# A change to a kernel

A Trainium2 kernel in raw Bass. Each change is traced through the code before it is run; then its result is given, and at the end why.

## The inputs

From the reference program:

~~~python
D_MODEL = 1024
BATCH = 1
SEQ = 2048
DEPTH = 1
D_LRU = D_MODEL // 2
D_CM = D_MODEL - D_LRU
D_MIX = D_LRU + D_CM
LRU_HEADS = 8
LRU_HEAD_DIM = D_LRU // LRU_HEADS
CM_GROUPS = 8
CONV_SHORT = 4
CONV_LONG = 31
LRU_C = 8.0
D_FF = ((8 * D_MODEL + 3 * 256 - 1) // (3 * 256)) * 256
D_IN = 2 * D_LRU + 2 * D_CM
EPS = 1e-6
kernel_name = "hymba_style_rglru_conformer_hybrid"
_drawn_inputs = setup_inputs
def setup_inputs(seed: int = 0) -> dict:
    key = jax.random.key(seed)
    ks = jax.random.split(key, 24)
    f32 = jnp.float32
    def nrm(k, shape, fan_in, scale=1.0):
        return jax.random.normal(k, shape, f32) * (scale * fan_in ** -0.5)
    def gain(k, shape):
        return 1.0 + 0.05 * jax.random.normal(k, shape, f32)
    def bias(k, shape):
        return 0.02 * jax.random.normal(k, shape, f32)
    u = jax.random.uniform(ks[9], (DEPTH, D_LRU), f32, 0.9, 0.999)
    a0 = u ** (1.0 / LRU_C)
    lru_lambda = jnp.log(a0) - jnp.log1p(-a0)
    return {
        "x": jax.random.normal(ks[0], (BATCH, SEQ, D_MODEL), f32),
        "norm_mix": gain(ks[1], (DEPTH, D_MODEL)),
        "w_in": nrm(ks[2], (DEPTH, D_MODEL, D_IN), D_MODEL),
        "conv4_w": nrm(ks[3], (DEPTH, CONV_SHORT, D_LRU), CONV_SHORT),
        "conv4_b": bias(ks[4], (DEPTH, D_LRU)),
        "gate_a_w": nrm(ks[5], (DEPTH, LRU_HEADS, LRU_HEAD_DIM, LRU_HEAD_DIM), LRU_HEAD_DIM),
        "gate_a_b": bias(ks[6], (DEPTH, D_LRU)),
        "gate_x_w": nrm(ks[7], (DEPTH, LRU_HEADS, LRU_HEAD_DIM, LRU_HEAD_DIM), LRU_HEAD_DIM),
        "gate_x_b": bias(ks[8], (DEPTH, D_LRU)),
        "lru_lambda": lru_lambda,
        "dw31_w": nrm(ks[10], (DEPTH, CONV_LONG, D_CM), CONV_LONG),
        "dw31_b": bias(ks[11], (DEPTH, D_CM)),
        "cm_ln_g": gain(ks[12], (DEPTH, D_CM)),
        "cm_ln_b": bias(ks[13], (DEPTH, D_CM)),
        "out_norm_lru": gain(ks[14], (DEPTH, D_LRU)),
        "out_norm_cm": gain(ks[15], (DEPTH, D_CM)),
        "w_out": nrm(ks[16], (DEPTH, D_MIX, D_MODEL), D_MIX, 0.5),
        "norm_ffn": gain(ks[17], (DEPTH, D_MODEL)),
        "w_gate": nrm(ks[18], (DEPTH, D_MODEL, D_FF), D_MODEL),
        "w_up": nrm(ks[19], (DEPTH, D_MODEL, D_FF), D_MODEL),
        "w_down": nrm(ks[20], (DEPTH, D_FF, D_MODEL), D_FF, 0.5),
        "norm_final": gain(ks[21], (D_MODEL,)),
    }
def setup_inputs(seed=0):
    import zlib
    import numpy as np
    out = dict(_drawn_inputs(seed))
    spreads = {}
    factors = {'gate_a_b': 8.0,
     'gate_x_b': 8.0,
     'dw31_b': 4.316,
     'cm_ln_g': 2.988,
     'cm_ln_b': 8.0,
     'out_norm_lru': 4.092,
     'out_norm_cm': 3.473,
     'norm_ffn': 3.088}
    for name, (base, spread) in spreads.items():
        noise = np.random.default_rng([zlib.crc32(name.encode()), seed]).standard_normal(out[name].shape)
        drawn = base * np.exp(spread * noise) if base else spread * noise
        out[name] = __import__('jax').numpy.asarray(drawn.astype(out[name].dtype))
    for name, factor in factors.items():
        out[name] = (out[name] * factor).astype(out[name].dtype)
    return out
~~~

## The kernel

This version passes the check below. Parts that the changes do not touch are left out, as marked.

~~~python
from contextlib import ExitStack
import concourse.bass as bass
from concourse import mybir
ALU = mybir.AluOpType
ACT = mybir.ActivationFunctionType
F32 = mybir.dt.float32
F32R = mybir.dt.float32r
BF16 = mybir.dt.bfloat16
P = 128
TILE = 512
KIB = 1024
EPS = 1e-6
LRU_C = 8.0
SCRATCH = 1024
def hybrid_block(nc, x, norm_mix, w_in, conv4_w, conv4_b, gate_a_w, gate_a_b, gate_x_w, gate_x_b,
                 lru_lambda, dw31_w, dw31_b, cm_ln_g, cm_ln_b, out_norm_lru, out_norm_cm,
                 w_out, norm_ffn, w_gate, w_up, w_down, norm_final, out):
    S, D = x.shape[1], x.shape[2]
    CH = conv4_b.shape[1]
    NJ = CH // P
    KD = D // P
# ... lines 22 to 24 left out
    HALF = 2 * TILE
    NH = S // HALF
    NS = HALF // TILE
    NT = S // P
    TPH = HALF // P
    UNITS = NH * NJ
    PPAIRS = 2 * UNITS
    FI = F // P // 2
    WOQ = KD // 2
# ... lines 34 to 39 left out
    w_out_r = w_out.rearrange("a (k p) n -> p (a k) n", p=P)
    w_gate_r = w_gate.rearrange("a (k p) n -> p (a k) n", p=P)
    w_up_r = w_up.rearrange("a (k p) n -> p (a k) n", p=P)
    w_down_r = w_down.rearrange("a (k p) n -> p (a k) n", p=P)
    R_DW, R_DWB = 0, TAPS31
    R_C4 = R_DWB + 1
    R_C4B = R_C4 + TAPS4
    R_BA, R_BX, R_LAM, R_LNG, R_LNB, R_ONL, R_ONC = range(R_C4B + 1, R_C4B + 8)
# ... lines 48 to 53 stand in the diff
    x2_scr = nc.dram_tensor("x2_scr", [NT, P, D], F32).ap()
    with ExitStack() as ctx:
        base = (nc.sbuf_base + 63) // 64 * 64
        def at(name, shape, dt, offset):
            return nc.alloc_sbuf_tensor_at(name, shape, dt, offset=base + offset)
        def sem(name):
            return ctx.enter_context(nc.semaphore(name))
        h_hi = at("h_hi", [P, KD, HALF], F32R, 0)
        h_lo = at("h_lo", [P, KD, HALF], F32R, 32 * KIB)
        wo_hi = at("wo_hi", [P, KD, D], F32R, 0)
        wo_lo = at("wo_lo", [P, KD, D], F32R, 32 * KIB)
# ... lines 65 to 78 left out
        f_raw = [at(f"f_raw{s}", [P, 2, HALF], F32, o * KIB) for s, o in enumerate((136, 160))]
        f_hi = [at(f"f_hi{s}", [P, 2, HALF], F32R, o * KIB) for s, o in enumerate((120, 0))]
        f_lo = [at(f"f_lo{s}", [P, 2, HALF], F32R, o * KIB) for s, o in enumerate((64, 80))]
        wd_raw = [at(f"wd_raw{s}", [P, 2, D], F32, o * KIB) for s, o in enumerate((184, 208))]
# ... lines 83 to 88 left out
        w_hi = [at(f"w_hi{s}", [P, 2, KD, P], F32R, (64 + 16 * s) * KIB) for s in range(2)]
        w_lo = [at(f"w_lo{s}", [P, 2, KD, P], F32R, (72 + 16 * s) * KIB) for s in range(2)]
# ... lines 91 to 97 left out
        w_raw = [at(f"w_raw{s}", [P, 2, KD, P], F32, (128 + 8 * s) * KIB) for s in range(2)]
        h2t = [at(f"h2t{s}", [P, KD, P], F32, (136 + 4 * s) * KIB) for s in range(2)]
        uw = at("uw", [P, HALF], F32, 144 * KIB)
        su = at("su", [P, HALF], F32, 148 * KIB)
# ... lines 102 to 110 stand in the diff
        glu = [at(f"glu{s}", [P, HALF + 32], F32, 184 * KIB + 4224 * (1 + s)) for s in range(2)]
        row = [at(f"row{n}", [P, D], F32, (168 + 4 * n) * KIB) for n in range(4)]
        nd = [at(f"nd{m}", [P, NJ, TILE], F32, o * KIB) for m, o in enumerate((168, 64, 144, 64))]
        nrs = [at(f"nrs{m}", [P, TILE], F32, o * KIB) for m, o in enumerate((176, 88, 94, 88))]
# ... lines 115 to 143 left out
        ps = [ctx.enter_context(nc.psum_tensor(f"ps{b}", [P, TILE], F32)) for b in range(4)]
        acc = ctx.enter_context(nc.psum_tensor("acc", [P, HALF], F32))
        ps += [acc[:, 0:TILE], acc[:, TILE:HALF]]
        ps += [ctx.enter_context(nc.psum_tensor(f"ps{b}", [P, TILE], F32)) for b in (6, 7)]
        ps = [b[:, :] for b in ps]
# ... lines 149 to 154 left out
        s_part = sem("par_transposed")
        s_parc = sem("par_copied")
# ... lines 157 to 165 left out
        s_aux_done = [sem(f"aux_done{b}") for b in range(2)]
        s_rr = sem("r_ready")
        s_w = [sem(f"w_loaded{s}") for s in range(2)]
        s_whi = sem("w_hi_ready")
# ... lines 170 to 175 stand in the diff
        s_two = sem("two_minus_p_ready")
        s_conv4 = sem("conv4_done")
# ... lines 178 to 191 left out
        s_fin = sem("unit_final")
        s_dst = [sem(f"d_stored{s}") for s in range(2)]
        s_yst = [sem(f"y_stored{s}") for s in range(2)]
# ... lines 195 to 197 left out
        s_dc = sem("centred")
# ... lines 199 to 208 left out
        s_rsts = sem("rms_cm_read")
        s_rms = sem("rms_ready")
        s_yswst = [sem(f"swish_stored{m}") for m in range(S // TILE)]
        s_yl = [sem(f"y_loaded{s}") for s in range(2)]
        s_yhi = sem("y_hi_ready")
        s_ylo = sem("y_lo_ready")
        s_out = [sem(f"out_bank_done{b}") for b in range(4)]
# ... lines 216 to 221 left out
        s_h2st = [sem(f"h2_stored{n}") for n in range(2)]
# ... lines 223 to 229 stand in the diff
        s_mraw = [sem(f"matrix_loaded{b}") for b in range(2)]
# ... lines 231 to 239 left out
        s_fst = [sem(f"f_stored{n}") for n in range(4)]
# ... lines 241 to 248 stand in the diff
        s_wdlo = sem("wd_lo_ready")
# ... lines 250 to 256 left out
        MATS = NH * MH
# ... lines 258 to 268 stand in the diff
        GATES_REST = (0, 0, 5)
        NORM_BETWEEN = (0, 1, 2)
# ... lines 271 to 280 left out
        def aux_g(u, st):
            return (TPH if u < NJ - 1 else NT) + NS * u + st
        FOLDS = [(0, "mean"), (0, "lru"), (0, "var"), (1, "var"), (1, "cm")]
        FOLDS += [(2, "mean"), (2, "var"), (2, "lru"), (3, "mean"), (2, "cm"), (3, "var"), (3, "lru"), (3, "cm")]
# ... lines 285 to 291 stand in the diff
        block = ctx.enter_context(nc.Block())
        @block.sync
        def _(sp_):
            def load_pair_from(q, a, b):
                sp_.dma_start(w_raw[q % 2][:, 0], a).then_inc(s_w[q % 2], 16)
                sp_.dma_start(w_raw[q % 2][:, 1], b).then_inc(s_w[q % 2], 16)
# ... lines 298 to 308 left out
            def store_d(u):
                h, j = divmod(u, NJ)
                sp_.wait_ge(s_conv31, u + 1)
                sp_.dma_start(d_scr[j, :, h * HALF:(h + 1) * HALF], dst[u % 2][:, :]).then_inc(s_dst[u % 2], 16)
            def store_y(u):
                h, j = divmod(u, NJ)
                sp_.wait_ge(s_fin, u + 1)
                sp_.dma_start(y_scr[j, :, h * HALF:(h + 1) * HALF], gel[u % 2][:, :]).then_inc(s_yst[u % 2], 16)
# ... lines 317 to 335 left out
            def load_norm(m):
                cols = slice(m * TILE, (m + 1) * TILE)
                sp_.dma_start(nd[m][:, :, :], d_scr[:, :, cols].rearrange("j p s -> p j s")).then_inc(s_nld[m], 16)
                sp_.dma_start(ny[m][:, :, :], y_scr[:, :, cols].rearrange("j p s -> p j s")).then_inc(s_nld[m], 16)
            def store_swish(m):
                cols = slice(m * TILE, (m + 1) * TILE)
                sp_.wait_ge(s_ysw, NJ * (m + 1))
                sp_.dma_start(d_scr[:, :, cols].rearrange("j p s -> p j s"), nd[m][:, :, :]).then_inc(s_yswst[m], 16)
            def units_stored(n):
# ... lines 345 to 361 stand in the diff
                cols = slice(w * P, (w + 1) * P)
                sp_.dma_start(y_raw[yb(w)][:, 0:NJ], y_scr[:, :, cols].rearrange("j p s -> p j s")).then_inc(s_yl[w % 2], 16)
                sp_.dma_start(y_raw[yb(w)][:, NJ:KD], d_scr[:, :, cols].rearrange("j p s -> p j s")).then_inc(s_yl[w % 2], 16)
            def load_residual(w):
                if w >= 4:
                    sp_.wait_ge(s_x2st[w % 2], 16 * ((w - 4) // 2 + 1))
                sp_.dma_start(row[w % 4][:, :], xr[w]).then_inc(s_xr[w % 4], 16)
# ... lines 369 to 377 left out
            def load_matrix(m, i=None):
# ... lines 379 to 381 left out
                if i is None:
                    cols = [slice(m // 2 % FI * 2 * P + n * P, m // 2 % FI * 2 * P + (n + 1) * P) for n in range(2)]
                else:
                    cols = [bass.ds(i * (2 * P) + n * P, P) for n in range(2)]
                for n, (k, c) in enumerate(((hi, 0), (lo, 0), (hi, 1), (lo, 1))):
                    sp_.dma_start(m_raw[b][:, n], source[:, k, cols[c]]).then_inc(s_mraw[b], 16)
# ... lines 388 to 431 stand in the diff
            for w in range(NT):
                for m, first in NORM_STEP.items():
                    if w == first + 4:
                        store_swish(m)
                        sp_.wait_ge(s_yswst[m], 16)
                        sp_.wait_ge(s_rm2, m + 1)
                        sp_.wait_ge(s_rm1, m + 1)
                if 2 <= w < NT - 2:
                    load_y(w + 2)
                if w == 3:
                    sp_.wait_ge(s_rm2, 2)
                    sp_.wait_ge(s_rm1, 2)
                    load_norm(3)
                if 1 <= w < NT - 1:
# ... lines 446 to 480 left out
            for h in range(NH):
# ... lines 482 to 494 left out
                with sp_.Fori(QUADS[-1] + 2 if h == 0 else 0, FI - 1) as i:
                    next_matrices(h, i, i)
                    store_f(h, bass.ds(i, 1), i)
                if h + 1 < NH:
                    next_matrices(h, FI - 1, FI - 1)
# ... lines 500 to 517 stand in the diff
                store_f(h, FI - 1, FI - 1)
# ... lines 519 to 528 stand in the diff
# ... lines 529 to 553 left out
        def _(pool):
# ... lines 555 to 611 left out
            def scan_input(u):
                pool.wait_ge(s_root, u + 1)
                pool.wait_ge(s_ic, u + 1)
                g.tensor_tensor(su[:, :], su[:, :], cv[u % 2][:, :], ALU.mult).then_inc(s_sic, 1)
            def fold(m, what):
                into = ny[m] if what == "lru" else nsq[m]
                source = nd[m] if what == "mean" else into
                pool.wait_ge(*{"mean": (s_nld[m], 32), "lru": (s_sqy, m + 1), "var": (s_sq, m + 1),
                               "cm": (s_sq2, m + 1)}[what])
# ... lines 621 to 626 stand in the diff
                    fold(0, "mean")
                if u == N0 + 1:
                    fold(0, "lru")
                    fold(0, "var")
                if 2 * u + 2 < PPAIRS:
                    split_lo(2 * u + 2)
                if u >= 1:
# ... lines 634 to 639 stand in the diff
                pool.wait_ge(s_chi, u + 1)
                g.tensor_tensor(c_lo[:, :], cv[u % 2][:, :], f32(c_hi[:, :]), ALU.subtract).then_inc(s_clo, 1)
                if 2 * u + 3 < PPAIRS:
# ... lines 643 to 660 stand in the diff
            output(UNITS - 1)
            fold(1, "cm")
            for w in range(3, NT):
                y_lo_part(w)
                for m, first in NORM_STEP.items():
                    if w == {2: 3, 3: 5}[m]:
                        fold(m, "mean")
                    if w - first == 2:
                        fold(m, "var")
                        fold(m, "lru")
                    if w - first == 4:
                        fold(m, "cm")
# ... lines 673 to 738 left out
        def _(act):
            a = nc.scalar
            steps = [0]
            def step(ins):
                steps[0] += 1
                ins.then_inc(s_act, 1)
                act.wait_ge(s_act, steps[0])
# ... lines 746 to 764 left out
            def squares_lru(m):
                act.wait_ge(s_nld[m], 32)
                a.activation(ny[m][:, :, :], ny[m][:, :, :], ACT.Square).then_inc(s_sqy, 1)
            def squares_cm(m):
                act.wait_ge(s_dc, m + 1)
                a.activation(nsq[m][:, :, :], nd[m][:, :, :], ACT.Square).then_inc(s_sq, 1)
# ... lines 771 to 858 left out
            def two_minus(u):
                act.wait_ge(s_p, u + 1)
                a.activation(su[:, :], uw[:, :], ACT.Identity, scale=-1.0, bias=two[:, 0:1]).then_inc(s_two, 1)
            def root(u):
                act.wait_ge(s_q, u + 1)
                a.activation(su[:, :], su[:, :], ACT.Sqrt).then_inc(s_root, 1)
                a.activation(uw[:, :], uw[:, :], ACT.Identity, scale=-1.0, bias=1.0).then_inc(s_a, 1)
            def c_split(u):
                act.wait_ge(s_conv4, u + 1)
# ... lines 868 to 873 stand in the diff
# ... lines 874 to 885 left out
            for u in range(UNITS):
# ... lines 887 to 893 left out
# ... lines 894 to 901 stand in the diff
# ... lines 902 to 904 left out
# ... lines 905 to 911 stand in the diff
# ... lines 912 to 914 left out
                if u == NJ - 1:
# ... lines 916 to 928 stand in the diff
                if u == N0 + 1:
                    norm_std(0, 7)
# ... lines 931 to 970 stand in the diff
                    a.copy(h2t[w % 2][:, 4 * b:4 * b + 4], ps[6 + b].rearrange("p (k s) -> p k s", k=4)
                           ).then_inc(s_h2c, 1)
# ... lines 973 to 979 left out
            def raw_hi(m, b, count):
                act.wait_ge(s_mraw[b], 64 * count)
                a.copy(b_hi[b][:, :, :, :], m_raw[b][:, 0:3]).then_inc(s_mhi, 1)
            def sums_hi(m, b):
                act.wait_ge(s_t, 4 * m + 4)
                a.copy(t_hi[b][:, :, :, :], t_sum[b][:, :, :, :]).then_inc(s_mhi, 1)
            for w in range(NT):
                if w == 1:
                    norm_swish(1)
                if 2 <= w < NT - 1:
                    y_split(w + 1)
                for m, first in NORM_STEP.items():
                    if w - first == 1:
                        squares_lru(m)
                        squares_cm(m)
                    if w - first == 2:
                        norm_std(m, 5)
                    if w - first == 3:
                        norm_rms_lru(m, 5)
                        norm_swish(m)
                    if w - first == 4:
                        norm_rms_cm(m, 5)
                if w == 3:
                    norm_rms_cm(1, 5)
                if w == NT - 1:
                    row_std(w)
                if w >= 1 and w < NT - 1:
                    h2_copy(w - 1)
                if w < NT - 1:
                    row_std(w)
                if w == LOAD_AT + 3:
                    act.wait_ge(s_a0, 64)
                    a_high(0)
# ... lines 1013 to 1015 left out
            act.wait_ge(s_out[3], NT)
# ... lines 1017 to 1037 left out
            def copy_p5(m, i, b, first=False):
# ... lines 1039 to 1043 left out
                a.copy(p5s[:, :], BANK_Z).then_inc(s_copy, 1)
            def copy_u2(m, i, b, first=False):
# ... lines 1046 to 1048 left out
                elif not first:
# ... lines 1050 to 1056 stand in the diff
                    act.wait_ge(s_pr[6], m)
# ... lines 1058 to 1083 left out
            def up_block(m, i, first=False, ends=None):
# ... lines 1085 to 1096 left out
                    chunks_hi(0, 0, 1, (s_pr[0], MATS), (s_pr[1], MATS))
# ... lines 1098 to 1107 stand in the diff
            gate_block(0, 0, first=True, starts=0)
# ... lines 1109 to 1140 left out
        def _(dve):
            v = nc.vector
            steps = [0]
            def step(ins):
                steps[0] += 1
                ins.then_inc(s_dve, 1)
                dve.wait_ge(s_dve, steps[0])
# ... lines 1148 to 1206 left out
            def norm_scale(m):
                dve.wait_ge(s_nstd, m + 1)
                step(v.reciprocal(nrs[m][:, :], nrs[m][:, :]))
                dve.wait_ge(s_sq, m + 1)
                v.tensor_tensor(nd[m][:, :, :], nd[m][:, :, :], nrs[m][:, None, :].broadcast_to([P, NJ, TILE]),
                                ALU.mult).then_inc(s_dn, 1)
# ... lines 1213 to 1216 left out
            def scan(u):
# ... lines 1218 to 1223 left out
                v.tensor_tensor_scan(cv[s][:, :], uw[:, :], su[:, :], 0.0 if h == 0 else hl[:, j:j + 1],
                                     ALU.mult, ALU.add).then_inc(s_h, 1)
# ... lines 1226 to 1240 stand in the diff
                if w % 4 == 0:
# ... lines 1242 to 1244 left out
                for group in range(2):
                    for dh in range(2):
                        e = 2 * group + dh
                        cols = slice(dh * TILE, (dh + 1) * TILE)
# ... lines 1249 to 1254 left out
            def conv31(u):
# ... lines 1256 to 1258 left out
                for k in range(TAPS31):
# ... lines 1260 to 1270 left out
                    if u == UNITS - 1 and place == ROW0_AT:
                        norm_rms(0)
# ... lines 1273 to 1280 stand in the diff
                    if k == 0:
                        dve.wait_ge(s_glu, (NS + 1) * (u + 1))
                        if u >= 1:
                            dve.wait_ge(s_conv31, u)
                        ins = v.tensor_scalar(acc[:, :], t[:, 0:HALF], col(j, R_DW), col(j, R_DWB), ALU.mult, ALU.add)
# ... lines 1286 to 1314 left out
            def weight_sum(m, b, n, loaded=None):
# ... lines 1316 to 1321 left out
                in0, in1 = ((raw[:, 3], raw[:, 1]), (raw[:, 2], raw[:, 3]), (raw[:, 2], t[:, 0]),
                            (raw[:, 0], t[:, 1]))[n]
                v.tensor_tensor(into, in0, in1, ALU.subtract).then_inc(s_t, 1)
            for w in range(NT):
                if w:
                    add_row(w)
                if w == 0:
                    norm_scale(1)
                dve.wait_ge(s_std2, w + 1)
                step(v.reciprocal(rstd[:, w:w + 1], rstd[:, w:w + 1]))
                if w == 0:
                    dve.wait_ge(s_gmix, 32)
# ... lines 1334 to 1336 left out
                v.scalar_tensor_tensor(out=hn[w % 2][:, :], in0=row[w % 4][:, :], scalar=rstd[:, w:w + 1],
                                       in1=g_row[:, :], op0=ALU.mult, op1=ALU.mult).then_inc(s_hn, 1)
# ... lines 1339 to 1418 left out
            DOWN = (2, 3, 6, 7, 4, 5, 0, 1)
# ... lines 1420 to 1443 left out
        def _(pe):
            def product(bank, lhs, rhs, chunks, start=True, stop=True, before=None, more=False):
                for n, c in enumerate(chunks):
                    if before:
                        before(c)
                    first, last = start and n == 0, stop and n == len(chunks) - 1
                    pe.matmul(bank, lhs[0](c), rhs[0](c), start=first, stop=False, skip_group_check=more)
                    pe.matmul(bank, lhs[0](c), rhs[1](c), start=False, stop=False, skip_group_check=more)
                    mm = pe.matmul(bank, lhs[1](c), rhs[0](c), start=False, stop=last, skip_group_check=more)
                return mm
# ... lines 1454 to 1473 left out
            def free_aux(b, use):
                turned = sum(aux_x(g) < use for g in range(NT))
                gates = sum(aux_g(u, st) < use for u in range(UNITS) for st in range(NS))
                if turned:
                    pe.wait_ge(s_hlo, 2 * (turned - 1) + b + 1)
                if gates:
                    pe.wait_ge(s_rr if b == 0 else s_ir, gates)
# ... lines 1481 to 1500 left out
            def norm_mean(m, bank):
                norm_rows(m, "mean", bank, s_mean)
# ... lines 1503 to 1516 left out
            def project(q):
# ... lines 1518 to 1523 left out
                def turn(st, e, k):
# ... lines 1525 to 1534 left out
                    if r == 0 and (st, e, k) in TURN_REST:
# ... lines 1536 to 1542 stand in the diff
                    pe.wait_ge(s_gws, 2)
                if u == N0:
                    pe.wait_ge(s_dc, 1)
                if u == N0 + 1:
                    pe.wait_ge(s_rsty, 1)
                    pe.wait_ge(s_nstd, 1)
                if u == N0 + 2:
                    pe.wait_ge(s_rsts, 1)
            def gates_tile(u, st):
                j = u % NJ
                cols = slice(st * TILE, (st + 1) * TILE)
                for e in range(2):
                    free_aux(e, aux_g(u, st))
                    product(ps[6 + e], (lambda c: gw_hi[:, j, e], lambda c: gw_lo[:, j, e]),
                            (lambda c: c_hi[:, cols], lambda c: c_lo[:, cols]), range(1)
                            ).then_inc(s_aux_done[e], 1)
            for u in range(UNITS):
                project(2 * u)
                if u >= 1:
                    gates_ready(u - 1)
                    gates_tile(u - 1, 0)
# ... lines 1564 to 1572 stand in the diff
                    if w:
                        pe.wait_ge(s_h2c, 2 * (w - 1) + b + 1)
                    else:
                        pe.wait_ge(s_nstd if b == 0 else s_rsty, 2)
                    for k in range(4):
# ... lines 1578 to 1585 stand in the diff
                if w == NORM_STEP[2] + 1:
                    pe.wait_ge(s_conv31, UNITS)
# ... lines 1588 to 1601 left out
            for w in range(NT):
                b = yb(w)
                pe.wait_ge(s_ylo, w + 1)
# ... lines 1605 to 1612 stand in the diff
                        if w:
                            pe.wait_ge(s_outf[e], w)
                        product(ps[e],
# ... lines 1616 to 1627 stand in the diff
# ... lines 1628 to 1679 left out
            DOWN = (2, 3, 6, 7, 4, 5, 0, 1)
# ... lines 1681 to 1721 left out
~~~

## The check

Each version is built for the chip and then run in the instruction-level simulator with its race detector on. The run must end, and the outputs must be finite and agree with the reference within bounds. A version can fail by a data race, a semaphore race, a deadlock, NaN or inf, wrong values, a read of memory that it has not written, or a refusal by the build. The simulator fills memory that was never written with NaN and refuses most reads of bytes that still belong to an earlier tile.

## Change 1, to the kernel above

~~~diff
--- before.py
+++ after.py
@@ -48,6 +48,7 @@
     NR = R_ONC + 1
     d_scr = nc.dram_tensor("d_scr", [NJ, P, S], F32).ap()
     y_scr = nc.dram_tensor("y_scr", [NJ, P, S], F32).ap()
+    wo_scr = nc.dram_tensor("wo_scr", [2, KD, P, D], F32).ap()
     h2_scr = nc.dram_tensor("h2_scr", [NH, P, KD, HALF], F32).ap()
     hs_scr = nc.dram_tensor("hs_scr", [4, P, KD // 2, TILE], F32).ap()
     f_scr = nc.dram_tensor("f_scr", [NH, FI, P, 2, HALF], F32).ap()
@@ -102,9 +103,12 @@
         ib = at("ib", [P, HALF], F32, 152 * KIB)
         sg = at("sg", [P, HALF], F32, 156 * KIB)
         dst = [at(f"dst{s}", [P, HALF], F32, (160 + 4 * s) * KIB) for s in range(2)]
-        y_raw = [at(f"y_raw{n}", [P, KD, P], F32, o * KIB) for n, o in enumerate((90, 112, 144, 148))]
-        y_hi = [at(f"y_hi{n}", [P, KD, P], F32R, o * KIB) for n, o in enumerate((104, 120, 152, 160))]
-        y_lo = [at(f"y_lo{n}", [P, KD, P], F32R, o * KIB) for n, o in enumerate((96, 124, 156, 164))]
+        y_raw = [at(f"y_raw{n}", [P, KD, P], F32, o * KIB) for n, o in enumerate((128, 112, 144, 148, 136))]
+        y_hi = [at(f"y_hi{n}", [P, KD, P], F32R, o * KIB) for n, o in enumerate((132, 120, 152, 160, 140))]
+        y_lo = [at(f"y_lo{n}", [P, KD, P], F32R, o * KIB) for n, o in enumerate((200, 124, 156, 164, 156))]
+        wo_raw = at("wo_raw", [P, D], F32, 208 * KIB)
+        wo_low = at("wo_low", [P, D], F32, 208 * KIB)
+        wo_high = at("wo_high", [P, D], F32, 212 * KIB)
         xt = [at(f"xt{s}", [P, D], F32, (168 + 4 * s) * KIB) for s in range(3)]
         gw_raw = at("gw_raw", [P, NJ, 2, P], F32, 180 * KIB)
         xl = at("xl", [P, HALF + 32], F32, 184 * KIB)
@@ -170,6 +174,12 @@
         s_wlo = sem("w_lo_ready")
         s_pair = [sem(f"pair_done{b}") for b in range(4)]
         s_free = [sem(f"pair_free{b}") for b in range(4)]
+        s_wold = sem("w_out_row_loaded")
+        s_wohi = sem("w_out_row_rounded")
+        s_wolo = sem("w_out_row_low")
+        s_wost = sem("w_out_row_stored")
+        s_krow = sem("h_row_last_used")
+        s_wo = [sem(f"w_out_loaded{n}") for n in range(2)]
         s_tap0 = sem("tap0_done")
         s_prod = sem("short_products_ready")
         s_cadd = sem("short_taps_added")
@@ -223,7 +233,7 @@
         s_x2st = [sem(f"x2_stored{n}") for n in range(2)]
         s_a0 = sem("first_half_loaded")
         s_sum0 = sem("first_half_sums")
-        s_ald = [sem(f"a_loaded{n}") for n in range(7)]
+        s_ald = [sem(f"a_loaded{n}") for n in range(3)]
         s_ahi = sem("a_hi_ready")
         s_alo_pool = sem("a_lo_by_pool")
         s_alo_dve = sem("a_lo_by_dve")
@@ -241,8 +251,7 @@
         s_qld = sem("quad_loaded")
         s_qs = sem("quad_summed")
         s_qst = sem("quad_stored")
-        s_fld = [sem(f"f_loaded{n}") for n in range(2)]
-        s_wdld = [sem(f"w_down_loaded{n}") for n in range(2)]
+        s_dld = [sem(f"down_loaded{n}") for n in range(2)]
         s_fhi = sem("f_hi_ready")
         s_flo = sem("f_lo_ready")
         s_wdhi = sem("wd_hi_ready")
@@ -258,11 +267,10 @@
         QUADS = (1, 2, 3, 4)
         N0 = NJ + 1
         SCAN_AT, CENTRE_AT, LATE_AT = 22, 16, 27
-        W_OUT_AT = (12, 14, 17, 19)
-        CENTRE_AT_LAST, ROW0_AT = 16, 24
+        CENTRE_AT_LAST, ROW0_AT = 28, 25
         X_NORM_AT = (7, 8, 9, 10, 12, 13, 14, 15)
         X_LO_AT = (9, 10, 11, 12, 14, 15, 16, 17)
-        SCAN_AT_LAST = 11
+        SCAN_AT_LAST = 19
         NORM_STEP = {2: 2, 3: 5}
         TURN_FIRST = {(1, 0, 0): 0, (1, 0, 4): 1, (1, 1, 0): 2, (1, 1, 4): 3}
         TURN_REST = {(0, 0, 1): 4, (0, 0, 5): 5, (0, 1, 1): 6, (0, 1, 5): 7}
@@ -285,7 +293,7 @@
         def folded(m, what):
             return 2 * (FOLDS.index((m, what)) + 1)
         def yb(w):
-            return w % 2 + 2 * (w // TPH)
+            return 4 if w == 1 else w % 2 + 2 * (w // TPH)
         AUX_USES = NT + NS * UNITS
         def w_out_gain(k):
             return col(k % NJ, R_ONL if k < NJ else R_ONC)
@@ -345,17 +353,27 @@
                 for s in range(2):
                     sp_.wait_ge(s_dst[s], 16 * n // 2)
                     sp_.wait_ge(s_yst[s], 16 * n // 2)
-            def load_w_out(n):
-                q = PPAIRS + n
-                sp_.wait_ge(s_wlo, q - 1)
-                for e in range(2):
-                    sp_.dma_start(w_raw[q % 2][:, e].rearrange("p k c -> p (k c)"),
-                                  w_out_r[:, 2 * n + e]).then_inc(s_w[q % 2], 16)
+            def load_out_row(k):
+                if k == 0:
+                    sp_.wait_ge(s_part, 1)
+                else:
+                    sp_.wait_ge(s_wost, 32 * k)
+                sp_.dma_start(wo_raw[:, :], w_out_r[:, k]).then_inc(s_wold, 16)
+            def store_out_row(k):
+                sp_.wait_ge(s_wohi, k + 1)
+                sp_.dma_start(wo_scr[0, k], wo_high[:, :]).then_inc(s_wost, 16)
+                sp_.wait_ge(s_wolo, k + 1)
+                sp_.dma_start(wo_scr[1, k], wo_low[:, :]).then_inc(s_wost, 16)
+            def place_out_row(k):
+                if k < KD - 1:
+                    sp_.wait_ge(s_krow, k + 1)
+                else:
+                    sp_.wait_ge(s_pair[3], PPAIRS)
+                sp_.dma_start(f32(wo_hi[:, k]), wo_scr[0, k]).then_inc(s_wo[k // NJ], 16)
+                sp_.dma_start(f32(wo_lo[:, k]), wo_scr[1, k]).then_inc(s_wo[k // NJ], 16)
             def load_raw(q):
                 if q < PPAIRS:
                     load_pair(q)
-                elif q < PPAIRS + WOQ:
-                    load_w_out(q - PPAIRS)
             def load_y(w):
                 if w >= 2:
                     sp_.wait_ge(s_ylo, w - 1)
@@ -388,44 +406,59 @@
             load_raw(2)
             load_raw(3)
             for u in range(UNITS):
+                if 1 <= u <= NJ:
+                    store_out_row(2 * u - 2)
+                    load_out_row(2 * u - 1)
                 if u == NJ - 1:
                     load_raw(2 * u + 4)
                     for g in range(TPH + 3, NT):
                         load_x(g)
-                    load_raw(2 * u + 5)
                 elif u == UNITS - 1:
+                    store_d(u - 1)
+                    for k in range(KD):
+                        if k == 2:
+                            store_swish(0)
+                        if k == 4:
+                            sp_.wait_ge(s_yswst[0], 16)
+                            load_y(0)
+                            load_y(1)
+                        place_out_row(k)
                     sp_.wait_ge(s_pair[3], PPAIRS)
                     load_norm(1)
-                    store_swish(0)
-                    sp_.wait_ge(s_yswst[0], 16)
-                    load_y(0)
+                    store_y(u - 1)
                 else:
                     load_raw(2 * u + 4)
+                if u == 0:
+                    load_out_row(0)
+                elif u < NJ:
+                    store_out_row(2 * u - 1)
+                    load_out_row(2 * u)
+                elif u == NJ:
+                    store_out_row(2 * u - 1)
+                if u < UNITS - 1:
                     load_raw(2 * u + 5)
                 if u == NJ - 2:
                     for g in range(TPH, TPH + 3):
                         load_x(g)
-                if u >= 1:
+                if 1 <= u < UNITS - 1:
                     store_d(u - 1)
                     store_y(u - 1)
                 if u == NJ:
                     units_stored(NJ)
                     sp_.wait_ge(s_aux_done[1], aux_x(NT - 1) + 1)
                     load_norm(0)
-            load_raw(PPAIRS + 2)
-            load_raw(PPAIRS + 3)
-            sp_.wait_ge(s_aux_done[1], AUX_USES)
-            load_y(1)
             for w in range(3):
                 load_residual(w)
             sp_.wait_ge(s_rm2, 1)
             sp_.dma_start(g_row[:, :], norm_ffn.broadcast_to([P, D])).then_inc(s_gmix, 16)
             load_y(2)
+            sp_.wait_ge(s_aux_done[1], AUX_USES)
             load_y(3)
             store_d(UNITS - 1)
             store_y(UNITS - 1)
             load_residual(3)
             units_stored(UNITS)
+            sp_.wait_ge(s_out[3], 2)
             load_norm(2)
             store_swish(1)
             sp_.wait_ge(s_yswst[1], 16)
@@ -500,18 +533,20 @@
                     sp_.wait_ge(s_qst, 64 * len(QUADS))
                     for n in range(7):
                         sp_.wait_ge(s_pr[n], MH)
+                        if n >= 3:
+                            sp_.wait_ge(s_ald[n % 3], 16 * (n // 3))
                         source = {0: quarter(1, "A12"), 1: quarter(1, "A11"), 6: quarter(1, "A22")}.get(n)
                         sp_.dma_start(a_raw[n][:, :, :], hs_scr[n - 2] if source is None else source
-                                      ).then_inc(s_ald[n], 16)
+                                      ).then_inc(s_ald[n % 3], 16)
                 else:
                     for n in range(4):
                         sp_.wait_ge(s_fst[n], 16 * FI)
-                    sp_.dma_start(f_raw[0][:, :, :], f_scr[0, 0]).then_inc(s_fld[0], 16)
+                    sp_.dma_start(f_raw[0][:, :, :], f_scr[0, 0]).then_inc(s_dld[0], 16)
                     sp_.wait_ge(s_t, 4 * MATS)
                     sp_.wait_ge(s_mlo, 2 * MATS - 1)
-                    sp_.dma_start(wd_raw[0][:, :, :], w_down_r[:, 0:2]).then_inc(s_wdld[0], 16)
-                    sp_.dma_start(f_raw[1][:, :, :], f_scr[0, 1]).then_inc(s_fld[1], 16)
-                    sp_.dma_start(wd_raw[1][:, :, :], w_down_r[:, 2:4]).then_inc(s_wdld[1], 16)
+                    sp_.dma_start(wd_raw[0][:, :, :], w_down_r[:, 0:2]).then_inc(s_dld[0], 16)
+                    sp_.dma_start(f_raw[1][:, :, :], f_scr[0, 1]).then_inc(s_dld[1], 16)
+                    sp_.dma_start(wd_raw[1][:, :, :], w_down_r[:, 2:4]).then_inc(s_dld[1], 16)
                     sp_.wait_ge(s_pr[6], MATS - 1)
                     for t in range(TPH):
                         sp_.dma_start(x2[0][t][:, :], x2_scr[t]).then_inc(s_x2ld, 16)
@@ -519,10 +554,10 @@
             def next_chunks(h, i, n, at_step):
                 sp_.wait_ge(s_flo, at_step + 1)
                 sp_.dma_start(f_raw[n][:, :, :], f_scr[h, i] if isinstance(i, int)
-                              else f_scr[h, bass.ds(i, 1)].rearrange("a p c s -> (a p) c s")).then_inc(s_fld[n], 16)
+                              else f_scr[h, bass.ds(i, 1)].rearrange("a p c s -> (a p) c s")).then_inc(s_dld[n], 16)
                 sp_.wait_ge(s_wdlo, at_step + 1)
                 sp_.dma_start(wd_raw[n][:, :, :], w_down_r[:, 2 * i:2 * i + 2] if isinstance(i, int)
-                              else w_down_r[:, bass.ds(2 * i, 2)]).then_inc(s_wdld[n], 16)
+                              else w_down_r[:, bass.ds(2 * i, 2)]).then_inc(s_dld[n], 16)
             def load_x2():
                 sp_.wait_ge(s_pr[6], MATS)
                 sp_.wait_ge(s_x2ld, 16 * TPH)
@@ -621,6 +656,13 @@
                 g.tensor_tensor(into[:, 0:2], source[:, 0:2], source[:, 2:4], ALU.add).then_inc(s_fold, 1)
                 pool.wait_ge(s_fold, folded(m, what) - 1)
                 g.tensor_tensor(into[:, 0], into[:, 0], into[:, 1], ALU.add).then_inc(s_fold, 1)
+            def y_lo_part(w):
+                pool.wait_ge(s_yhi, w + 1)
+                g.tensor_tensor(y_lo[yb(w)][:, :, :], y_raw[yb(w)][:, :, :], f32(y_hi[yb(w)][:, :, :]),
+                                ALU.subtract).then_inc(s_ylo, 1)
+            def out_row_lo(k):
+                pool.wait_ge(s_wohi, k + 1)
+                g.tensor_tensor(wo_low[:, :].bitcast(F32R), wo_raw[:, :], wo_high[:, :], ALU.subtract).then_inc(s_wolo, 1)
             gated(0)
             for u in range(UNITS):
                 if u == N0:
@@ -634,6 +676,8 @@
                     gated_input(u - 1)
                     decay(u - 1)
                     decay_square(u - 1)
+                if 1 <= u <= NJ:
+                    out_row_lo(2 * u - 1)
                 short_sums(u)
                 if u >= 1:
                     scan_input(u - 1)
@@ -643,18 +687,16 @@
                     split_lo(2 * u + 3)
                 if u + 1 < UNITS:
                     gated(u + 1)
+                if u < NJ:
+                    out_row_lo(2 * u)
+                if u == UNITS - 1:
+                    y_lo_part(0)
+                    y_lo_part(1)
                 if u >= 1:
                     output(u - 1)
-            def y_lo_part(w):
-                pool.wait_ge(s_yhi, w + 1)
-                g.tensor_tensor(y_lo[yb(w)][:, :, :], y_raw[yb(w)][:, :, :], f32(y_hi[yb(w)][:, :, :]),
-                                ALU.subtract).then_inc(s_ylo, 1)
             gated_input(UNITS - 1)
-            pool.wait_ge(s_yst[0], 16 * UNITS // 2)
-            y_lo_part(0)
             decay(UNITS - 1)
             decay_square(UNITS - 1)
-            y_lo_part(1)
             scan_input(UNITS - 1)
             fold(1, "var")
             y_lo_part(2)
@@ -868,6 +910,19 @@
                 if u >= 1:
                     act.wait_ge(s_aux_done[1], aux_g(u - 1, NS - 1) + 1)
                 a.copy(c_hi[:, :], cv[u % 2][:, :]).then_inc(s_chi, 1)
+            def out_row_hi(k):
+                act.wait_ge(s_wold, 16 * (k + 1))
+                if k == 0:
+                    act.wait_ge(s_parc, 2)
+                else:
+                    act.wait_ge(s_wost, 32 * k)
+                step(a.activation(wo_raw[:, :], wo_raw[:, :], ACT.Copy, scale=w_out_gain(k)))
+                a.copy(wo_high[:, :].bitcast(F32R), wo_raw[:, :]).then_inc(s_wohi, 1)
+            def y_split(w):
+                act.wait_ge(s_yl[w % 2], 32 * (w // 2 + 1))
+                if w >= 2:
+                    act.wait_ge(s_out[3], w - 1)
+                a.copy(y_hi[yb(w)][:, :, :], y_raw[yb(w)][:, :, :]).then_inc(s_yhi, 1)
             act.wait_ge(s_init, 9)
             for g in range(3):
                 x_std(g)
@@ -894,8 +949,15 @@
                 if u == NJ - 1:
                     for g in range(TPH, TPH + 3):
                         x_std(g)
+                if 1 <= u <= NJ:
+                    out_row_hi(2 * u - 1)
                 if u == N0 + 2:
                     norm_swish(0)
+                if u == UNITS - 1:
+                    two_minus(u - 1)
+                    root(u - 1)
+                    y_split(0)
+                    y_split(1)
                 evacuate(u, 0, False)
                 if u == NJ - 1:
                     x_hi(TPH)
@@ -905,7 +967,7 @@
                     x_hi(TPH + 2)
                     x_hi(TPH + 3)
                     x_std(TPH + 5)
-                if u >= 1:
+                if 1 <= u < UNITS - 1:
                     two_minus(u - 1)
                 evacuate(u, 1, False)
                 short_product(u, 3)
@@ -916,13 +978,15 @@
                     x_hi(TPH + 5)
                     x_std(TPH + 7)
                     x_hi(TPH + 6)
-                if u >= 1:
+                if 1 <= u < UNITS - 1:
                     root(u - 1)
                 if u == NJ - 1:
                     x_hi(TPH + 7)
                 if 2 * u + 3 < PPAIRS:
                     split_hi(2 * u + 3)
                 c_split(u)
+                if u < NJ:
+                    out_row_hi(2 * u)
                 if u == N0:
                     squares_lru(0)
                     squares_cm(0)
@@ -931,40 +995,17 @@
                     norm_rms_lru(0, 6)
                 if u == N0 + 2:
                     norm_rms_cm(0, 6)
-            def w_out_hi(n):
-                q = PPAIRS + n
-                act.wait_ge(s_w[q % 2], 32 * (q // 2 + 1))
-                if n == 0:
-                    act.wait_ge(s_pair[3], PPAIRS)
-                for e in range(2):
-                    ins = a.activation(wo_hi[:, 2 * n + e], w_raw[q % 2][:, e].rearrange("p k c -> p (k c)"),
-                                       ACT.Copy, scale=w_out_gain(2 * n + e))
-                ins.then_inc(s_whi, 1)
-            def y_split(w):
-                act.wait_ge(s_yl[w % 2], 32 * (w // 2 + 1))
-                if w >= 2:
-                    act.wait_ge(s_out[3], w - 1)
-                a.copy(y_hi[yb(w)][:, :, :], y_raw[yb(w)][:, :, :]).then_inc(s_yhi, 1)
-            w_out_hi(0)
-            w_out_hi(1)
             gates(UNITS - 1)
-            act.wait_ge(s_fin, UNITS - 1)
-            y_split(0)
             gate_functions(UNITS - 1)
-            w_out_hi(2)
+            squares_lru(1)
             two_minus(UNITS - 1)
-            w_out_hi(3)
-            squares_lru(1)
-            y_split(1)
+            y_split(2)
+            root(UNITS - 1)
             squares_cm(1)
-            root(UNITS - 1)
-            y_split(2)
             norm_rms_lru(1, 7)
             norm_std(1, 6)
             def h2_copy(w):
-                if w == 0:
-                    act.wait_ge(s_wlo, PPAIRS + WOQ)
-                elif w >= 2:
+                if w >= 2:
                     act.wait_ge(s_h2st[w % 2], 16 * (w // 2))
                 for b in range(2):
                     act.wait_ge(s_tr[b], w + 1)
@@ -1050,7 +1091,7 @@
                     act.wait_ge(s_fm, 3 * i - 1)
                 a.copy(u2s[:, :], BANK_X[b]).then_inc(s_copy, 1)
             def second_a_high(n):
-                act.wait_ge(s_ald[n], 16)
+                act.wait_ge(s_ald[n % 3], 16 * (n // 3 + 1))
                 a_high(n)
             def gate_block(m, i, first=False, starts=None):
                 if not first:
@@ -1098,10 +1139,10 @@
                 else:
                     copy_y(m + 1, i + 1, 0)
             def chunks_hi(j, n, count, f_free, wd_free):
-                act.wait_ge(s_fld[n], 16 * count)
+                act.wait_ge(s_dld[n], 32 * count)
                 act.wait_ge(*f_free)
                 a.copy(f_hi[n][:, :, :], f_raw[n][:, :, :]).then_inc(s_fhi, 1)
-                act.wait_ge(s_wdld[n], 16 * count)
+                act.wait_ge(s_dld[n], 32 * count)
                 act.wait_ge(*wd_free)
                 a.copy(wd_hi[n][:, :, :], wd_raw[n][:, :, :]).then_inc(s_wdhi, 1)
             copy_y(0, 0, 0, first=True)
@@ -1226,15 +1267,6 @@
                 if h == 0:
                     dve.wait_ge(s_h, u + 1)
                     v.tensor_copy(hl[:, j:j + 1], cv[s][:, HALF - 1:HALF]).then_inc(s_hl, 1)
-            def w_out_lo(n):
-                q = PPAIRS + n
-                dve.wait_ge(s_whi, q + 1)
-                for e in range(2):
-                    k = 2 * n + e
-                    ins = v.scalar_tensor_tensor(out=wo_lo[:, k], in0=w_raw[q % 2][:, e].rearrange("p k c -> p (k c)"),
-                                                 scalar=w_out_gain(k), in1=f32(wo_hi[:, k]),
-                                                 op0=ALU.mult, op1=ALU.subtract)
-                ins.then_inc(s_wlo, 1)
             def add_row(w):
                 if w == 4:
                     norm_rms(1)
@@ -1273,8 +1305,6 @@
                         add_row(0)
                     if u == UNITS - 1 and place == CENTRE_AT_LAST:
                         norm_centre(1, 6)
-                    if u == UNITS - 1 and place in W_OUT_AT:
-                        w_out_lo(W_OUT_AT.index(place))
                     if place == LATE_AT:
                         if u == N0 + 1:
                             norm_scale(0)
@@ -1536,7 +1566,28 @@
                         turn_x(h * TPH + TURN_REST[st, e, k])
                     if r == 2 * NJ - 1 and h + 1 < NH and (st, e, k) in TURN_FIRST:
                         turn_x((h + 1) * TPH + TURN_FIRST[st, e, k])
-                pair(w_hi[q % 2], w_lo[q % 2], h_hi, h_lo, q if q else None, tiles if r == 0 else None, turn)
+                if q == PPAIRS - 1:
+                    last_pair(q)
+                else:
+                    pair(w_hi[q % 2], w_lo[q % 2], h_hi, h_lo, q if q else None, tiles if r == 0 else None, turn)
+            def last_pair(q):
+                whi, wlo = w_hi[q % 2], w_lo[q % 2]
+                for b in range(4):
+                    pe.wait_ge(s_free[b], q)
+                for k in range(KD):
+                    for st in range(NS):
+                        cols = slice(st * TILE, (st + 1) * TILE)
+                        for e in range(2):
+                            if (st, e, k) == (1, 1, 0):
+                                gates_tile(q // 2 - 1, 1)
+                            mm = product(ps[2 * st + e],
+                                         (lambda k: whi[:, e, k], lambda k: wlo[:, e, k]),
+                                         (lambda k: h_hi[:, k, cols], lambda k: h_lo[:, k, cols]),
+                                         [k], start=k == 0, stop=k == KD - 1)
+                            if k == KD - 1:
+                                mm.then_inc(s_pair[2 * st + e], 1)
+                            elif (st, e) == (1, 1):
+                                mm.then_inc(s_krow, 1)
             def gates_ready(u):
                 pe.wait_ge(s_clo, u + 1)
                 if u == 0:
@@ -1564,9 +1615,12 @@
                 project(2 * u + 1)
             pe.wait_ge(s_rr, NS * (UNITS - 1))
             norm_sums_cm(0, 6)
-            gates_ready(UNITS - 1)
-            for st in range(NS):
-                gates_tile(UNITS - 1, st)
+            def last_gates():
+                gates_ready(UNITS - 1)
+                for st in range(NS):
+                    gates_tile(UNITS - 1, st)
+                free_aux(0, AUX_USES)
+                norm_mean(1, 6)
             def turn_h2(w):
                 pe.wait_ge(s_hn, w + 1)
                 for b in range(2):
@@ -1578,8 +1632,6 @@
                         c = (4 * b + k) * P
                         mm = pe.transpose(ps[6 + b][:, k * P:(k + 1) * P], hn[w % 2][:, c:c + P], ident[:, :])
                     mm.then_inc(s_tr[b], 1)
-            free_aux(0, AUX_USES)
-            norm_mean(1, 6)
             for b in range(4):
                 pe.wait_ge(s_free[b], PPAIRS)
             def norm_steps(w):
@@ -1605,8 +1657,10 @@
                 for group in range(2):
                     if group:
                         norm_steps(w)
+                    if group and w == 1:
+                        last_gates()
                     if w == 0:
-                        pe.wait_ge(s_wlo, PPAIRS + WOQ // 2 * (group + 1))
+                        pe.wait_ge(s_wo[group], 2 * 16 * NJ)
                     for dh in range(2):
                         e = 2 * group + dh
                         cols = slice(dh * TILE, (dh + 1) * TILE)
@@ -1616,12 +1670,13 @@
                                 (lambda k: y_hi[b][:, k], lambda k: y_lo[b][:, k]),
                                 (lambda k: wo_hi[:, k, cols], lambda k: wo_lo[:, k, cols]),
                                 range(group * NJ, (group + 1) * NJ)).then_inc(s_out[e], 1)
-                if w == 0:
+                if w == 2:
                     free_aux(1, AUX_USES)
                     norm_sums_lru(1, 7)
                     pe.wait_ge(s_dc, 2)
                     norm_var(1, 6)
-                if 1 <= w < NT - 1:
+                    turn_h2(0)
+                if 2 <= w < NT - 1:
                     turn_h2(w - 1)
             BANKS = [[ps[4], ps[5], ps[0], ps[5], ps[0], ps[5], ps[5]], [ps[4], ps[1], ps[0], ps[1], ps[0], ps[1], ps[1]]]
             def matrix_product(n, m, i, b, new_half=None, first=False):
~~~

### Trace

1. The diff, in its order.
 - New DRAM tensor `wo_scr`.
 - `y_raw`, `y_hi`, `y_lo` get a fifth slot and new offsets for slot 0. New `wo_raw`/`wo_low` (both 208 KiB) and `wo_high` (212 KiB).
 - Semaphores: seven added for w_out rows; `s_ald` goes from 7 to 3; `s_fld` and `s_wdld` merge into `s_dld`.
 - Places: `CENTRE_AT_LAST` 28, `ROW0_AT` 25, `SCAN_AT_LAST` 19. `yb(1)` becomes 4.
 - Sync: w_out rows are loaded, stored and placed; unit 7 is reordered; `load_y(0)` and `load_y(1)` come earlier.
 - Sync, later: gated `s_ald` loads and `s_dld` loads.
 - Pool: `out_row_lo` added, `y_lo_part(0/1)` moved into unit 7.
 - ACT: `out_row_hi` added; `y_split(0/1)`, `two_minus(6)` and `root(6)` moved earlier; the tail is reordered; `h2_copy(0)` loses its `s_wlo` wait; `s_ald` and `s_dld` waits change.
 - DVE: `w_out_lo` removed.
 - PE: `last_pair`; `last_gates` at w=1; the norm-1 sums and `turn_h2(0)` move from w=0 and w=1 to w=2.

2. Sizes. `CH` is 512 and `D` 1024, so NJ=4, KD=8, NH=2, UNITS=8, PPAIRS=16, NT=16, TPH=8, N0=5. A `y` tile is 8·128·4 = 4 KiB and a w_out row is 4 KiB. `wo_high` ends at 216 KiB, exactly where the existing `wd_raw[1]` ends, so the layout does not grow there. Seven semaphores are added and six removed.

3. Row pipeline. `load_out_row(k)` waits `s_wost` at `32 * k`, both stores of row k-1, before it overwrites `wo_raw`. ACT scales the row in place through `step`, then rounds it into `wo_high`. Pool subtracts into `wo_low`, the same bytes as `wo_raw`, element by element. The stores wait `s_wohi` and `s_wolo` at k+1. The trips give row 0 in unit 0, rows 1 and 2 in unit 1, and row 7 in unit 4. Each row's load precedes its store on sync, and ACT and Pool meet rows in the same order. No count is off.

4. Placement. Do the DMAs into `wo_hi[:, k]` hit live `h_hi`? Both rows are 4 KiB at 4k KiB. `last_pair` raises `s_krow` on the (1,1) product, the last use of h row k, and row 7 waits `s_pair[3]` at 16. The Trainium skill's TensorE page says matmuls complete in program order, so the earlier three products of row k are covered. Each `s_wo[n]` collects 4 rows × 2 × 16 = 128, which is the awaited `2 * 16 * NJ`. This closes. Whether the builder accepts f32r matmul operands filled by a DMA through an f32 view is not shown.

5. Does ACT's early `y_split(0)` lock unit 7? It needs `load_y(0)`, hence `s_krow` 4, hence `s_free[b] >= 15`, the evacuation of pair 14. `evacuate(7, 0/1, False)` comes after `y_split`. The other evacuations fall in omitted lines; with `short_product` following the False ones, these look like pair 15. `store_swish(0)` needs `norm_swish(0)`, which ACT issues just before. The printed lines show no cycle here.

6. Slots for tile 1. `h2t[0]` at 136 KiB overlays `y_raw[4]`, and `h2t[1]` at 140 KiB overlays `y_hi[4]`. `h2_copy(0)` waits `s_tr`, raised by `turn_h2(0)` at PE w=2, after the w=1 products, which themselves waited `s_ylo` 2. That covers both overlays. `y_lo[4]` at 156 KiB shares `sg`, whose users are left out.

7. Merged semaphores. `chunks_hi` waits `32 * count`, so both loads must land; the next f load follows `s_flo`, which follows that wait. For `s_ald`, load 3 is issued only after `s_ald[0]` reaches 16, and load 6 after 32. The full counts remain unambiguous.

8. PE tail. w=0 runs its products after `s_wo`. DVE's `add_row(0)` at place 25 of `conv31(7)` releases the banks. PE w=1 waits `s_outf[e] >= 1`, does group 0, then `last_gates()` with `norm_mean(1, 6)`, then group 1. DVE reaches `norm_centre(1, 6)` at place 28, after place 25, so that order agrees. With the former `CENTRE_AT_LAST` of 16 it would not have agreed, so this part is consistent.

9. Next on PE is w=2. Its products start with `if w: pe.wait_ge(s_outf[e], w)`, that is `s_outf[e] >= 2`. Only after both groups does `if w == 2:` run `norm_sums_lru(1, 7)`, wait `s_dc` 2, and run `norm_var(1, 6)`. Who raises `s_outf` to 2? The banks hold tile 1 of the output, and `add_row`, with its `group`/`dh`/`e`/`cols` loop, drains them. Its increment line is omitted, but the name and the reuse of `ps[e]` need the drain of tile 1, which is `add_row(1)`.

10. Where is `add_row(1)`? In DVE's `for w in range(NT)` loop, `if w: add_row(w)` runs it at w=1. The w=0 trip comes first and contains `if w == 0: norm_scale(1)`. `norm_scale(1)` begins with `dve.wait_ge(s_nstd, m + 1)`, that is 2. Could `s_nstd` reach 2 without PE w=2? `norm_std(0, 7)` accounts for the first count; the second is ACT's `norm_std(1, 6)`, which reads the variance in bank 6. `norm_var(1, 6)` is the only printed producer of that, now behind the w=2 products. ACT's preceding `norm_rms_lru(1, 7)` likewise needs `norm_sums_lru(1, 7)` from the same block.

11. The cycle is therefore: PE w=2 products wait for `add_row(1)`; `add_row(1)` stands behind `norm_scale(1)` on DVE; `norm_scale(1)` waits for `norm_std(1, 6)` on ACT; and that waits for `norm_var(1, 6)`, behind the same products on PE. Does an escape exist? The Trainium skill's PSUM page gives strict FIFO for ScalarE and VectorE and in-order matmuls, and a sequencer wait cannot be overtaken by later work here. The diff changes neither DVE's loop nor `norm_scale`. Before the change the block ran at `w == 0`, whose products have no `s_outf` wait, so the chain was open.

12. Weighing. The cycle is independent of timing: it arises on every schedule once unit 7 and output tile 1 finish. The possible earlier faults (`y_lo[0]` at 200 KiB, `sg`) rest on omitted lines and have no printed conflict; the f32r producer rests on what the builder accepts, which is not shown. The forecast is that the run stops in the output phase with PE, DVE and ACT waiting on one another.

Verdict before the run: it deadlocks (chance of passing: 5 in 100).

### Result

The version deadlocked.

~~~text
DeadlockException: Deadlock detected!
simulate(): machine quiescent with 65 timeline(s) still parked — deadlock:
  core 0 I-1506: parked on SemWait { wait: SyncWait { sync_type: semaphore, id: 176, ant_name: Some("squares2_ready"), wait_mode: sem_ge_imm, wait_value: Some(2), wait_reg: None }, receive_overhead_ns: 35 }
  core 0 I-2556: parked on SemWait { wait: SyncWait { sync_type: semaphore, id: 179, ant_name: Some("rms_lru_done"), wait_mode: sem_ge_imm, wait_value: Some(2), wait_reg: None }, receive_overhead_ns: 8 }
[cut]
~~~

## Trying a fix

Steps 9 to 11 found this cycle. In the cut message, `squares2_ready` at 2 is likely Pool's `fold(1, "cm")`, and `rms_lru_done` at 2 likely another tile-1 norm wait, both downstream of `norm_std(1, 6)`. With the order on DVE and ACT kept, the norm-1 block must precede the products awaiting `s_outf[e] >= 2`.

~~~diff
--- before.py
+++ after.py
@@ -1671,5 +1671,5 @@
                                 (lambda k: wo_hi[:, k, cols], lambda k: wo_lo[:, k, cols]),
                                 range(group * NJ, (group + 1) * NJ)).then_inc(s_out[e], 1)
-                if w == 2:
+                if w == 1:
                     free_aux(1, AUX_USES)
                     norm_sums_lru(1, 7)
~~~

At `w == 1` the block follows `last_gates()` and `norm_mean(1, 6)`, and precedes the wait for `s_outf[e] >= 2`. `s_dc` 2 comes from place 28, and `turn_h2(0)` needs only the w=0 trip of DVE and ACT's `row_std(0)`, so neither needs PE's w=2. No address or count changes. `turn_h2(0)` still follows tile 1's products, which protects slot 4. The remaining risk is a later fault, in left-out lines or slot overlays, that the deadlock hid. Chance of passing: 82 in 100.

The patched version passed the check.

The pass bears out that the place of the norm-1 block was the fault; a chip was not tried. It cures, giving up only the places at w=2, `turn_h2(0)` included. Moving only `norm_scale(1)` behind `add_row(1)` would not serve: DVE's w=0 trip also waits `s_std2` at 1, which by its name comes from ACT's `row_std(0)`, and that stands behind `norm_rms_lru(1, 7)` and `norm_std(1, 6)`, which need the block. The body of `row_std` is left out. "Needs only" omits `pe.wait_ge(s_nstd if b == 0 else s_rsty, 2)`. Both message readings guess at left-out lines; `rms_lru_done` may be upstream, in `norm_rms_lru(1, 7)`, which ACT runs before `norm_std(1, 6)`.

## Why change 1 failed

A cyclic wait. The deciding rule comes from the code: each engine's waits stand in program order, so no work behind a wait can satisfy it. Before the change the same DVE order was protected by the sums at w=0, whose products skip the `s_outf` wait. A chip would hang too, since the Trainium skill's hang page lists unsatisfiable semaphore waits as a cause.

The trace in hindsight. The forecast was right, by the real cause. Steps 9 to 11 decided it, and they hold.

Step 9 rested on the omitted increment of `s_outf`, step 10 on the omitted bodies of `norm_std` and `norm_rms_lru`, and step 5 guessed which pair the False evacuations serve.

The doubt in step 4 about DMA-filled f32r operands is settled as far as the build goes: the program was built and run. The patched version keeps the offsets of `y_lo[0]` and of `y_lo[4]` over `sg`, and it passed, so the check found no fault in those overlays.

To carry over. When a block of matmuls moves to a later tile of a PE loop, take the bank-free wait of that tile and check that the engine raising it does not first wait, through others, for the moved block's result.
